# A change to a kernel

A Trainium2 kernel in raw Bass. Each change is traced through the code before it is run; then its result is given, and at the end why.

## The inputs

From the reference program:

~~~python
D_MODEL = 1024
BATCH = 1
SEQ = 256
DEPTH = 2
MEM_LEN = 256
N_MIXERS = 2
N_LAYERS_A = (DEPTH + 1) // 2
N_LAYERS_B = DEPTH // 2
MEM_HEADS = 4
MEM_HEAD_DIM = 128
MEM_W = MEM_HEADS * MEM_HEAD_DIM
CHUNK = 128
A_WIDTH = D_MODEL
A_GROUPS = 8
A_GROUP_DIM = A_WIDTH // A_GROUPS
MLA_HEADS = 8
Q_LORA = 512
KV_LORA = 256
NOPE_DIM = 128
ROPE_DIM = 64
V_DIM = 128
QK_DIM = NOPE_DIM + ROPE_DIM
ROPE_BASE = 10000.0
Q_BLOCK = 128
N_GROUPS = 4
EXPERTS_PER_GROUP = 8
N_EXPERTS = N_GROUPS * EXPERTS_PER_GROUP
TOP_K = 2
EXPERT_FF = 256
TOKEN_BLOCK = 2048
EPS = 1e-6
N_A_LAYERS = (DEPTH + 1) // 2
N_B_LAYERS = DEPTH // 2
HEAD_DIM = 64
ATTN_SCALE = HEAD_DIM ** -0.5
A_DILATED = ((128, 1), (512, 4), (2048, 16))
A_N_GROUPS = 3
A_HEADS_PER_GROUP = D_MODEL // HEAD_DIM
A_HEADS = A_N_GROUPS * A_HEADS_PER_GROUP
A_GROUP_WIDTH = A_HEADS_PER_GROUP * HEAD_DIM
A_IN_COLS = A_N_GROUPS * 3 * A_GROUP_WIDTH
B_HEADS = D_MODEL // HEAD_DIM
B_WIDTH = B_HEADS * HEAD_DIM
def setup_inputs(seed=0):
    out = dict(first_inputs(seed))
    for name, value in second_inputs(seed + 1).items():
        if name != "x":
            out[name + "_2"] = value
    return out
def setup_inputs(seed=0):
    import zlib
    import numpy as np
    out = dict(_drawn_inputs(seed))
    spreads = {}
    factors = {'mem_norm_g': 3.932,
     'mem_qn_g': 2.844,
     'mem_kn_g': 4.848,
     'b_q_norm_g': 5.319,
     'b_kv_norm_g': 2.891,
     'b_qn_g': 3.58,
     'b_kn_g': 3.843,
     'moe_b_group': 5.043,
     'moe_b_expert': 4.476,
     'b_ada_2': 2.771,
     'norm_mix_2': 8.0,
     'norm_ffn_2': 3.989,
     'rel_bias_2': 4.653,
     'a_q_norm_2': 8.0,
     'a_k_norm_2': 8.0,
     'b_f_bias_2': 41.877,
     'b_q_norm_2': 8.0,
     'b_k_norm_2': 8.0,
     'router_group_b_2': 8.0,
     'router_expert_b_2': 8.0}
    for name, (base, spread) in spreads.items():
        noise = np.random.default_rng([zlib.crc32(name.encode()), seed]).standard_normal(out[name].shape)
        drawn = base * np.exp(spread * noise) if base else spread * noise
        out[name] = __import__('jax').numpy.asarray(drawn.astype(out[name].dtype))
    for name, factor in factors.items():
        out[name] = (out[name] * factor).astype(out[name].dtype)
    return out
~~~

## The kernel

This version passes the check below. Parts that the changes do not touch are left out, as marked.

~~~python
from contextlib import ExitStack
import numpy as np
import concourse.bass as bass
from concourse import mybir
F32 = mybir.dt.float32
F32R = mybir.dt.float32r
I32 = mybir.dt.int32
U32 = mybir.dt.uint32
BF16 = mybir.dt.bfloat16
ALU = mybir.AluOpType
ACT = mybir.ActivationFunctionType
X = mybir.AxisListType.X
P = 128
T = 256
TT = T // P
D = 1024
KT = D // P
# ... lines 18 to 21 left out
FF = 256
PIECE = 2048
BANK = 512
S2 = 2 * T
# ... lines 26 to 32 stand in the diff
        self.base = 0
    def at(self, n):
        return self.sem, self.base + n
    def passed(self, n):
        self.base += n
class Stream:
    def __init__(self, ring, loaded, used):
        self.ring, self.loaded, self.used = ring, loaded, used
        self.size = ring.shape[1]
# ... lines 42 to 45 left out
    def add(self, aps):
        for ap in aps:
            n = ap.shape[1]
            at = self.place[-1][1] if self.place else 0
            if at + n > self.size:
# ... lines 51 to 56 left out
    def raw(self, i):
        lo, hi = self.place[i]
        return self.ring[:, lo:hi]
    def view(self, i, k):
        return self.raw(i).rearrange("p (k n) -> p k n", k=k)
    def landed(self, i):
        return self.loaded[i % len(self.loaded)], 16 * (i // len(self.loaded) + 1)
    def issue(self, nc, sp, used, upto=None):
        end = len(self.chunks) if upto is None else upto
        while self.issued < end and self.need[self.issued] <= used:
# ... lines 67 to 69 left out
            nc.sync.dma_start(self.raw(i), self.chunks[i]).then_inc(self.loaded[i % len(self.loaded)], 16)
# ... lines 71 to 73 left out
        self.sem, self.n = sem, 0
# ... lines 75 to 79 left out
    out, at = [], 0
# ... lines 81 to 85 left out
def build(nc, A, out, stop=99):
    ctx = ExitStack()
    with ctx:
        def sem(name):
            return ctx.enter_context(nc.semaphore(name))
# ... lines 91 to 96 left out
        def sbuf(stack, name, shape, dt=F32):
            uniq[0] += 1
            return stack.enter_context(nc.sbuf_tensor(f"{name}_{uniq[0]}", shape, dt))
# ... lines 100 to 106 left out
        PS = ctx.enter_context(nc.psum_tensor("PS", [P, 8, BANK], F32))
        ring = sbuf(ctx, "ring", [P, RING])
        chunk_used = sem("chunk_used")
        stream = Stream(ring, [sem(f"chunk_loaded{i}") for i in range(LOADS)], chunk_used)
# ... lines 111 to 134 left out
        def experts(name, n, aside=0):
# ... lines 136 to 154 left out
        hT = sbuf(ctx, "hT", [P, KT, T])
        catT = sbuf(ctx, "catT", [P, 12, T])
        ident = sbuf(ctx, "ident", [P, P])
# ... lines 158 to 182 left out
        mem_kv = sbuf(first_block, "mem_kv", [P, PIECE])
# ... lines 184 to 277 left out
        def norm_to_T(src, gain, shift, dst, keep=None, normed=False):
            with ExitStack() as st:
# ... lines 280 to 284 left out
                def _(act):
                    if not normed:
                        on_act(act)
                    for b in (0, 1):
                        act.wait_ge(*xt_ready.at(b + 1))
                        for k in (2 * b, 2 * b + 1):
                            nc.scalar.activation(dst[:, k, :], PS[:, b, (k % 2) * T:(k % 2 + 1) * T], ACT.Identity,
                                                 scale=gain[:, k:k + 1],
# ... lines 293 to 454 left out
        def head_rms(z, groups, hd, rows_scaled=True):
            with ExitStack() as st:
                junk = sbuf(st, "hjunk", [P, groups, hd])
# ... lines 458 to 474 left out
        def project_heads(srcT, first, jobs, aside=None):
# ... lines 476 to 821 left out
        def attention(heads, causal, key_bias=None, key_loaded=None, row_scale=None):
# ... lines 823 to 829 left out
            with ExitStack() as st:
# ... lines 831 to 923 left out
                def _(act):
                    for i in range(n + 2):
# ... lines 926 to 931 left out
                        if i < n:
# ... lines 933 to 935 left out
                            for t in range(TT):
                                for y in range(2):
                                    dst = p[:, i % 3, y, at[t]:at[t] + width[t]]
                                    src = PS[:, 2 * (i % 2) + y, at[t]:at[t] + width[t]] if key_bias is None else dst
                                    scale = -1.0 if key_bias is not None else 1.0 if row_scale is None else row_scale[:, t, 2 * i + y:2 * i + y + 1]
# ... lines 941 to 946 left out
        def dilated_attention(heads, bias, bias_load):
            n = len(heads) // 2
            with ExitStack() as st:
# ... lines 950 to 1037 left out
                def _(dve):
# ... lines 1039 to 1041 left out
                    def scale(i, t):
# ... lines 1043 to 1107 left out
        def place_dense_programs(name, eng):
            for n, (at, back, ahead_of_branch, bases, program) in enumerate(dense_programs[name]):
# ... lines 1110 to 1119 left out
        def moe(m, first, E, gain, shift, gate, then):
# ... lines 1121 to 1124 left out
            XB = ((0, 1, 2, 3), (4, 5, 6, 7))
            wr, br = router_weights(m)
# ... lines 1127 to 1137 stand in the diff
                lg = sbuf(st, "rl", [P, TT, C])
                el = sbuf(st, "el", [P, TT, E])
# ... lines 1140 to 1144 left out
                top = sbuf(st, "top", [P, TT, 8])
                top_at = sbuf(st, "top_at", [P, TT, 8], U32)
# ... lines 1147 to 1177 stand in the diff
                r_ready, c_ready = sig("router_ready"), sig("comb_ready")
                rank_made, rank_rows, rank_rows_taken = sig("rank_made"), sig("rank_rows"), sig("rank_rows_taken")
                exp_in, exp_out = sig("r_exp_in"), sig("r_exp_out")
                picks_ready, rank_ready = sig("picks_ready"), sig("rank_ready")
                gather_ready, xs_ready, xs_taken_act, xs_taken_dve = sig("gather_ready"), sig("xs_ready"), sig("xs_taken"), sig("xs_taken_dve")
# ... lines 1183 to 1186 left out
                ct_ready, ct_sb, c_stored = sig("combT_ready"), sig("combT_taken"), sig("comb_stored")
                gate_ready, up_ready, silu_ready = sig("gate_ready"), sig("up_ready"), sig("silu_ready")
                hid_ready, up_taken = sig("hid_ready"), sig("up_taken")
# ... lines 1190 to 1192 left out
                y_high, y_low, combined, y_ready = sig("y_high"), sig("y_low"), sig("y_combined"), sig("y_ready")
                y_gated, rows_gated = sig("y_gated"), sig("rows_gated")
                dense_down, comb_parts = sig("dense_down"), sig("comb_parts")
                x_added, out_stored = sig("x_added"), sig("out_stored")
                cb_loaded = [sig(f"cb_loaded{j}") for j in range(4)]
                block = st.enter_context(nc.Block())
                pieces = expert_pieces(E, aside)
                def piece(e, j):
# ... lines 1201 to 1211 stand in the diff
                    while n < len(pieces) and pieces[n] in gone:
                        n += 1
# ... lines 1214 to 1216 left out
                def window_of(eng, e, t):
                    return eng.value_load(table[0:1, t * E + e:t * E + e + 1], min_val=0, max_val=S2)
# ... lines 1219 to 1228 stand in the diff
                            c, t = n // TT, n % TT
                            sp.wait_ge(*x_added.at(n + 1))
                            nc.sync.dma_start(out[:, t, c * BANK:(c + 1) * BANK], x[:, t, c * BANK:(c + 1) * BANK]).then_inc(out_stored.sem, 16)
                        sp.wait_ge(*out_stored.at(16 * 2 * TT))
                @block.gpsimd
                def _(pool):
                    def padded(t):
                        return xsT[:].rearrange("p k t s -> p k (t s)")[:, :, t * HALF:S2 + 2 * HALF]
                    def first_windows(starts):
                        pool.wait_ge(*tail_zeroed.at(1))
                        for h in range(2):
                            ks = slice(4 * h, 4 * h + 4)
                            for q, at in enumerate(starts):
# ... lines 1242 to 1244 left out
                                nc.gpsimd.tensor_copy(xf[:, 0, ks, q * HALF:(q + 1) * HALF], padded(q // 2)[:, ks, bass.ds(at, HALF)]).then_inc(win_ready.sem, 1)
# ... lines 1246 to 1253 left out
                    def every_token(pool):
                        pool.wait_ge(*ct_sb.at(1))
                        nc.gpsimd.dma_start(A["comb_dram"][0:E, :], combT).then_inc(c_stored.sem, 16)
                        pool.wait_ge(*c_stored.at(16))
                        for e in range(E):
                            if e >= 4:
                                pool.wait_ge(*up_taken.at(e - 3))
                            nc.gpsimd.dma_start(cb[:, e % 4, :], A["comb_dram"][e:e + 1, :].to_broadcast([P, T])).then_inc(cb_loaded[e % 4].sem, 16)
# ... lines 1262 to 1266 left out
                    for i in range(1, NP):
# ... lines 1268 to 1270 left out
                        for q, at in enumerate(starts):
                            nc.gpsimd.tensor_copy(xf[:, i % 2, :, q * HALF:(q + 1) * HALF], padded(q // 2)[:, :, bass.ds(at, HALF)]).then_inc(win_ready.sem, 1)
                    for j in range(4):
                        nc.gpsimd.sem_inc(cb_loaded[j].sem, 16 * (E // 4))
                    nc.gpsimd.sem_inc(c_stored.sem, 16)
# ... lines 1276 to 1279 left out
                def _(pe):
# ... lines 1281 to 1294 left out
                    if gate is not None:
                        for k in range(KT):
                            last = nc.tensor.matmul(PS[:, 6 + k // 4, (k % 4) * P:(k % 4 + 1) * P],
                                                    gate[:, k:k + 1].to_broadcast([P, P]), ident[:], start=True, stop=True)
# ... lines 1299 to 1305 left out
                    for h in range(2):
                        for t in range(TT):
# ... lines 1308 to 1310 left out
                            elif t == 1 and gate is not None:
                                pe.wait_ge(*gate_taken.at(1))
# ... lines 1313 to 1319 stand in the diff
                        for j, column in enumerate(columns):
                            for t in range(TT):
                                last = nc.tensor.matmul(PS[t * WIN:(t + 1) * WIN, bank, j * P:(j + 1) * P],
                                                        sc[:, column, t:t + 1].to_broadcast([P, WIN]), ident[:], start=True, stop=True)
# ... lines 1324 to 1331 left out
                    def gate_up_all(e):
                        pe.wait_ge(*stream.landed(piece(e, 0)))
                        pe.wait_ge(*stream.landed(piece(e, 1)))
                        if e >= 2:
                            pe.wait_ge(*silu_ready.at(e - 1))
                            pe.wait_ge(*up_taken.at(e - 1))
                        for g, bank, done in ((0, 4, gate_ready), (1, 6, up_ready)):
                            for f2 in range(2):
                                for k in range(KT):
                                    last = nc.tensor.matmul(PS[:, bank + e % 2, f2 * T:(f2 + 1) * T], gate_up_weights(e, k)[:, g, f2 * P:(f2 + 1) * P],
                                                            h_again[:, k, :], start=k == 0, stop=k == KT - 1)
                            last.then_inc(done.sem, 1)
# ... lines 1344 to 1355 stand in the diff
                        for y in range(2):
                            pe.wait_ge(*stream.landed(piece(2 * i + y, half_of_k)))
# ... lines 1358 to 1363 left out
                        for k in range(4 * half_of_k, 4 * half_of_k + 4):
                            for q in range(4):
                                lanes = slice(q * HALF, (q + 1) * HALF)
                                last = nc.tensor.matmul(PS[lanes, 4 + i % 2, :].rearrange("p (g f) -> p g f", g=2),
                                                        xf[:, i % 2, k, lanes], gate_up_weights(2 * i + q % 2, k),
                                                        start=k == 0, stop=k == KT - 1)
                        last.then_inc((half_ready, z_ready)[half_of_k].sem, 1)
# ... lines 1371 to 1377 stand in the diff
                            pe.wait_ge(*down_landed(2 * i + y))
                        pe.wait_ge(*turn_taken.at(i + 1))
                        for c in halves:
                            if i:
                                pe.wait_ge(*(y_low if gate is None else y_gated).at(2 * (i - 1) + c + 1))
                            for f2 in range(2):
# ... lines 1384 to 1390 stand in the diff
                            pe.wait_ge(*rank_rows_taken.at(1))
                            pe.wait_ge(*weight_rows_taken.at(1))
                        pe.wait_ge(*back_ready.at(i + 1))
                        for c in range(2):
                            if i == NP - 1 and c == 1:
                                pe.wait_ge(*(y_high if gate is None else y_gated).at(2 * NP))
                                for t in range(TT):
                                    lanes = slice(t * WIN, (t + 1) * WIN)
                                    last = nc.tensor.matmul(PS[:, 2 * t + c, :], back[lanes, i % 2, :].bitcast(F32), last_rows[lanes],
                                                            start=False, stop=True, skip_group_check=True)
                                last.then_inc(y_ready.sem, 1)
# ... lines 1402 to 1408 left out
                            if i == NP - 1:
                                last.then_inc(y_ready.sem, 1)
                            elif c == 1:
                                last.then_inc(combined.sem, 1)
                    pe.wait_ge(*table_ready.at(1))
                    def every_token(pe):
# ... lines 1415 to 1426 left out
                        last.then_inc(ct_ready.sem, 1)
# ... lines 1428 to 1437 left out
                        pe.wait_ge(*ct_sb.at(1))
# ... lines 1439 to 1447 left out
                        nc.tensor.sem_inc(combined.sem, NP - 1)
                        pe.wait_ge(*dense_down.at(E))
                        nc.tensor.sem_inc(y_ready.sem, 2)
# ... lines 1451 to 1475 left out
                    nc.tensor.sem_inc(ct_ready.sem, 1)
                    nc.tensor.sem_inc(xt_ready.sem, 4)
                    if then == "store":
# ... lines 1479 to 1481 left out
                def _(act):
                    for t in range(TT):
                        nc.scalar.activation(junk, x[:, t, :], ACT.Square, accum_out=stat[:, 0, t:t + 1]).then_inc(sq_ready.sem, 1)
                        act.wait_ge(*sq_ready.at(t + 1))
                    act.wait_ge(*ms_ready.at(1))
# ... lines 1487 to 1493 stand in the diff
                    act.wait_ge(*exp_in.at(1))
                    nc.scalar.activation(eg[:], eg[:], ACT.Exp).then_inc(exp_out.sem, 1)
                    act.wait_ge(*exp_in.at(2))
                    nc.scalar.activation(sc[:, 5, :], sc[:, 4, :], ACT.Exp).then_inc(exp_out.sem, 1)
                    for h in range(2):
                        for t in range(TT):
                            b = 2 * h
                            act.wait_ge(*xs_ready.at(4 * h + 2 * t + 1))
                            for k in (2 * b, 2 * b + 1):
                                last = nc.scalar.activation(xsT[:, k, t, 0:T], PS[:, XB[t][b], (k % 2) * T:(k % 2 + 1) * T], ACT.Identity,
                                                            scale=gain[:, k:k + 1], bias=shift[:, k:k + 1] if shift is not None else 0.0)
                            last.then_inc(xs_taken_act.sem, 1)
                    def take_ranks_and_weights(act):
                        act.wait_ge(*rank_rows.at(1))
                        nc.scalar.copy(ranks, PS[:, 0, 0:T]).then_inc(rank_rows_taken.sem, 1)
                        act.wait_ge(*weight_rows.at(1))
                        nc.scalar.copy(weights, PS[:, 1, 0:T]).then_inc(weight_rows_taken.sem, 1)
                    act.wait_ge(*table_ready.at(1))
                    def every_token(act):
                        take_ranks_and_weights(act)
                        act.wait_ge(*ct_ready.at(1))
                        nc.scalar.copy(combT, PS[0:E, 4, 0:T]).then_inc(ct_sb.sem, 1)
                        for e in range(E):
                            act.wait_ge(*gate_ready.at(e + 1))
                            if e >= 2:
                                act.wait_ge(*hid_ready.at(e - 1))
                            nc.scalar.activation(sg[:, e % 2, :], PS[:, 4 + e % 2, :], ACT.Silu).then_inc(silu_ready.sem, 1)
# ... lines 1521 to 1525 left out
                    def high(i):
                        for c in range(2):
                            act.wait_ge(*down_ready.at(2 * i + c + 1))
                            if c == 1 and 2 * i + 1 >= aside:
# ... lines 1530 to 1537 stand in the diff
                            elif gate is None:
                                nc.scalar.activation(yk(i, 0, c), PS[:, 6 + c, :], ACT.Copy, scale=slot_w[:, i % 2, :]).then_inc(y_high.sem, 1)
                            else:
                                act.wait_ge(*y_gated.at(2 * i + c + 1))
                                nc.scalar.copy(yk(i, 0, c), gated[:, c, :]).then_inc(y_high.sem, 1)
                    nc.scalar.sem_inc(ct_sb.sem, 1)
                    nc.scalar.activation(stat[:, 2, 30:31], ones_f[:, 0:1], ACT.Silu)
                    take_ranks_and_weights(act)
                    for i in range(NP):
                        act.wait_ge(*half_ready.at(i + 1))
# ... lines 1548 to 1554 stand in the diff
                    nc.scalar.sem_inc(silu_ready.sem, E - NP)
                    nc.scalar.br(f"rejoin_act_{m}")
                    nc.switch_bb(f"rejoin_act_{m}", parent=before_branch)
                    if then != "store":
                        nc.scalar.activation(stat[:, 2, 30:31], ones_f[:, 0:1], ACT.Sqrt)
                    if then == "norm":
                        for n in range(2 * TT):
                            c, t = n // TT, n % TT
                            act.wait_ge(*x_added.at(n + 1))
                            nc.scalar.activation(junk[:, 0:BANK], x[:, t, c * BANK:(c + 1) * BANK], ACT.Square, accum_out=stat[:, 0, n:n + 1]).then_inc(sq_ready.sem, 1)
# ... lines 1565 to 1568 left out
                        nc.scalar.activation(x_normed[:, 1, :], x[:, 1, :], ACT.Copy, scale=rs[:, 1:2])
                    if then == "store":
# ... lines 1571 to 1573 left out
                def _(dve):
                    def b(a, n):
                        return a.unsqueeze(2).to_broadcast([P, TT, n])
                    def first_max(oh, val, mxv, n, tmp):
# ... lines 1578 to 1581 left out
                        dlink(nc.vector.tensor_tensor(oh, tmp, b(sc[:, 7, :], n), ALU.is_equal))
                    def mean(n):
                        dve.wait_ge(*sq_ready.at(n * TT))
                        nc.vector.tensor_scalar(stat[:, 1, 0:TT], stat[:, 0, 0:TT], 1.0 / D, EPS, ALU.mult, ALU.add).then_inc(ms_ready.sem, 1)
                    def take_xt(b):
                        dve.wait_ge(*xt_ready.at(b + 1))
                        nc.vector.tensor_tensor(hT[:, 2 * b:2 * b + 2, :], PS[:, b, :].rearrange("p (k t) -> p k t", k=2),
# ... lines 1589 to 1594 left out
                    nc.vector.reciprocal(rs, stat[:, 2, 0:TT]).then_inc(rs_ready.sem, 1)
                    if shift is not None:
                        dlink(nc.vector.tensor_tensor(bias_row[:], br[:, 0:C], PS[:, 5, 0:C], ALU.add))
                    brow = br[:, 0:C] if shift is None else bias_row[:]
# ... lines 1599 to 1605 stand in the diff
                    for t in range(TT):
                        dlink(nc.vector.scalar_tensor_tensor(lg[:, t, :], PS[:, 4, t * 64:t * 64 + C], rs[:, t:t + 1], brow, ALU.mult, ALU.add))
# ... lines 1608 to 1635 left out
                    for t in range(TT):
                        own = slot_no[:, t * T:(t + 1) * T]
                        dlink(nc.vector.tensor_scalar(tmp[:, 0:T], own, sc[:, 8, t:t + 1], None, ALU.is_equal))
                        nc.vector.scalar_tensor_tensor(gather[:, t, :], own, sc[:, 9, t:t + 1], tmp[:, 0:T], ALU.is_equal, ALU.add).then_inc(gather_ready.sem, 1)
# ... lines 1640 to 1643 left out
                    def take_gathered(h, t):
                        b = 2 * h + 1
                        dve.wait_ge(*xs_ready.at(4 * h + 2 * t + 2))
# ... lines 1647 to 1676 left out
                    def every_token(dve):
# ... lines 1678 to 1688 left out
                        for k in range(KT):
                            dve.wait_ge(*xt_taken.at(4 + k // 2 + 1))
                            nc.vector.tensor_tensor(h_again[:, k, :], h_again[:, k, :], PS[:, 6, 0:T], ALU.mult).then_inc(h_scaled.sem, 1)
                            dve.wait_ge(*h_scaled.at(k + 1))
                            nc.vector.tensor_scalar(h_again[:, k, :], h_again[:, k, :], shift[:, k:k + 1] if shift is not None else 0.0, None, ALU.add).then_inc(h_shifted.sem, 1)
                        for e in range(E):
# ... lines 1695 to 1700 left out
                            dve.wait_ge(*silu_ready.at(e + 1))
# ... lines 1702 to 1704 left out
                            nc.vector.tensor_tensor(hid[:, e % 2, :, :].rearrange("p f t -> p (f t)"), up[:, e % 2, :], sg[:, e % 2, :],
                                                    ALU.mult).then_inc(hid_ready.sem, 1)
                        dve.wait_ge(*dense_down.at(E))
                        nc.vector.sem_inc(chunk_used, 3 * E - aside - dense_used(E - 3))
# ... lines 1709 to 1713 left out
                        if gate is not None:
                            nc.vector.sem_inc(y_gated.sem, 2 * NP)
                            for t in range(TT):
                                ps = PS[:, 2 * t:2 * t + 2, :].rearrange("p b n -> p (b n)")
                                nc.vector.tensor_tensor(ps, ps, grow[:], ALU.mult).then_inc(rows_gated.sem, 1)
                    far_from_here("vector", f"every_product_{m}", f"rejoin_dve_{m}", every_token)
                    before_branch = nc.cur_bb
                    nc.vector.br_cond(fits(nc.vector) > 0, on_true=f"product_{m}", on_false=f"every_product_{m}")
# ... lines 1722 to 1728 stand in the diff
                    def slots(i):
                        if i == 0:
# ... lines 1731 to 1733 left out
                        nc.vector.tensor_scalar(picked[:], ranks, slot_of[:, i:i + 1], None, ALU.is_equal).then_inc(picked_ready.sem, 1)
                        dve.wait_ge(*picked_ready.at(i + 1))
                        nc.vector.tensor_tensor_reduce(weighed[:], picked[:], weights, 1.0, 0.0, ALU.mult, ALU.add,
                                                       slot_w[:, i % 2, :]).then_inc(slot_w_ready.sem, 1)
                        if i >= 2:
                            dve.wait_ge(*combined.at(i - 1))
                        nc.vector.tensor_tensor(back[:, i % 2, :], picked[:, 0:P], picked[:, P:2 * P], ALU.add).then_inc(back_ready.sem, 1)
                    def gate_rows(i, c):
# ... lines 1742 to 1745 left out
                        nc.vector.scalar_tensor_tensor(gated[:, c, :], PS[:, 6 + c, :], slot_w[:, i % 2, :], grow[:, c * BANK:(c + 1) * BANK],
                                                       ALU.mult, ALU.mult).then_inc(y_gated.sem, 1)
                    def low(i, c):
# ... lines 1749 to 1753 left out
                        else:
                            nc.vector.tensor_tensor(yk(i, 1, c), gated[:, c, :], high, ALU.subtract).then_inc(y_low.sem, 1)
# ... lines 1756 to 1775 left out
                    if gate is not None:
                        nc.vector.sem_inc(rows_gated.sem, TT)
                    nc.vector.sem_inc(hid_ready.sem, E - NP)
# ... lines 1779 to 1786 left out
                    if gate is not None:
                        dve.wait_ge(*rows_gated.at(TT))
                    for c in range(2):
                        dve.wait_ge(*y_ready.at(c + 1))
                        for t in range(TT):
                            r = x[:, t, c * BANK:(c + 1) * BANK]
                            nc.vector.tensor_tensor(r, r, PS[:, 2 * t + c, :], ALU.add).then_inc(x_added.sem, 1)
                    if then == "norm":
# ... lines 1795 to 1797 left out
                        nc.vector.scalar_tensor_tensor(stat[:, 1, 0:TT], stat[:, 0, 2:4], 1.0 / D, stat[:, 0, 4:6], ALU.mult, ALU.add).then_inc(ms_ready.sem, 1)
                        dve.wait_ge(*rt_ready.at(2))
                        nc.vector.reciprocal(rs, stat[:, 2, 0:TT]).then_inc(rs_ready.sem, 1)
                        dve.wait_ge(*rs_ready.at(2))
                        dve.wait_ge(*x_added.at(2 * TT))
                        nc.vector.tensor_scalar(x_normed[:, 0, :], x[:, 0, :], rs[:, 0:1], None, ALU.mult)
                    if then == "store":
                        nc.vector.br(block.end_bb)
                        place_dense_programs("vector", dve)
                for s in (gate_ready, up_ready, silu_ready, hid_ready, up_taken, dense_down):
# ... lines 1808 to 1814 left out
                norms = 2 if then == "norm" else 1
                for s, k in ((xt_ready, 8), (xt_taken, 8), (sq_ready, TT + (2 * TT if then == "norm" else 0)), (ms_ready, norms), (rt_ready, norms),
                             (rs_ready, norms), (xn_high, TT), (xn_low, TT), (gate_made, gate is not None), (gate_taken, gate is not None),
# ... lines 1818 to 1824 stand in the diff
        ang_ready, t_made, t_done = sig("ang_ready"), sig("bias_made"), sig("bias_done")
        def table_on_pe(pe):
# ... lines 1827 to 1859 left out
        def table_on_sp(sp):
            sp.wait_ge(*t_done.at(1))
            nc.sync.dma_start(A["bias_dram"], bm[:].unsqueeze(1).to_broadcast([48, 23, 384])).then_inc(bias_stored.sem, 16)
        table = {"tensor": table_on_pe, "vector": table_on_dve, "scalar": table_on_act, "sync": table_on_sp}
        def memory_keys():
            with ExitStack() as st:
                z = sbuf(st, "z_rows", [P, TT, 512])
                junk = sbuf(st, "junk", [P, D])
# ... lines 1868 to 1882 left out
                def _(pe):
# ... lines 1884 to 1896 left out
                    pe.wait_ge(*stream.landed(c_mem))
                    project(0, 0)
                    project(0, 1)
                    pe.wait_ge(*stream.landed(c_mem + 1))
# ... lines 1901 to 1920 left out
                def _(act):
# ... lines 1922 to 1929 left out
                    for b in range(2):
                        act.wait_ge(*turned.at(b + 1))
                        for k in (2 * b, 2 * b + 1):
                            nc.scalar.activation(hT[:, k, :], PS[:, b, (k % 2) * T:(k % 2 + 1) * T], ACT.Copy, scale=gain[:, k:k + 1]).then_inc(taken_act.sem, 1)
# ... lines 1934 to 1950 left out
                    nc.scalar.activation(junk[:], z[:].rearrange("p t n -> p (t n)"), ACT.Square).then_inc(squared.sem, 1)
# ... lines 1952 to 1966 left out
                def _(dve):
                    def row_factors(n, at):
                        dve.wait_ge(*summed.at(n))
                        nc.vector.tensor_scalar(stat[:, 1, at], stat[:, 0, at], 1.0 / D, EPS, ALU.mult, ALU.add).then_inc(meant.sem, 1)
# ... lines 1971 to 1973 left out
                    for b in range(2, 4):
                        dve.wait_ge(*turned.at(b + 1))
                        for k in (2 * b, 2 * b + 1):
                            nc.vector.tensor_scalar(hT[:, k, :], PS[:, b, (k % 2) * T:(k % 2 + 1) * T], gain[:, k:k + 1], None, ALU.mult).then_inc(taken_dve.sem, 1)
# ... lines 1978 to 2002 left out
        class MemoryPart:
# ... lines 2004 to 2072 left out
            def act_exp(self, act, i):
                act.wait_ge(*self.bias_ready.at(i + 1))
                for y in range(2):
                    for t in range(TT):
                        last = nc.scalar.activation(self.p[:, i, y, t * T:(t + 1) * T], self.banks(i)[:, y, t * T:(t + 1) * T], ACT.Exp,
                                                    scale=self.f[:, 2, 2 * i + y, t:t + 1], bias=self.mx[:, i, 1, y, t:t + 1],
# ... lines 2079 to 2121 left out
        if stop >= 1:
            with ExitStack() as st:
# ... lines 2124 to 2126 left out
                junk = memory.p[:, 0].rearrange("p y k -> p (y k)")
# ... lines 2128 to 2304 left out
        if stop >= 3:
            with ExitStack() as st:
# ... lines 2307 to 2313 left out
                with ExitStack() as s2:
# ... lines 2315 to 2325 left out
                    tmp = sbuf(s2, "rope_tmp", [P, 8, 32])
# ... lines 2327 to 2330 left out
                    rs = stat[:, 3, 0:TT]
# ... lines 2332 to 2724 left out
def kernel(**inputs):
# ... lines 2726 to 2730 left out
        parts, at = [], 0
# ... lines 2732 to 2758 left out
    for m in range(4):
        s, l = ("moe_w_", m) if m < 2 else ("w_", m - 2)
        e = "" if m < 2 else "_2"
        wg, wu, wd = (a[f"{s}{n}{e}"][l] for n in ("gate", "up", "down"))
        E = wg.shape[0]
# ... lines 2764 to 2788 left out
    col_at, at = {}, 0
    for name, part in col_parts:
# ... lines 2791 to 2801 left out
    A = {"col_at": col_at}
    arrays = {}
    for name, v in feeds.items():
        v = np.ascontiguousarray(v)
        arrays[f"in_{name}"] = v
        A[name] = nc.dram_tensor(f"in_{name}", v.shape, mybir.dt.from_np(v.dtype), kind="ExternalInput").ap()
    A["silu_dram"] = nc.dram_tensor("silu_dram", (1, D), F32).ap()
    A["comb_dram"] = nc.dram_tensor("comb_dram", (32, T), F32).ap()
    A["bias_dram"] = nc.dram_tensor("bias_dram", (48, 23, 384), F32).ap()
    A["cum_dram"] = nc.dram_tensor("cum_dram", (16, T), F32).ap()
# ... lines 2812 to 2817 left out
~~~

## The check

Each version is built for the chip and then run in the instruction-level simulator with its race detector on. The run must end, and the outputs must be finite and agree with the reference within bounds. A version can fail by a data race, a semaphore race, a deadlock, NaN or inf, wrong values, a read of memory that it has not written, or a refusal by the build. The simulator fills memory that was never written with NaN and refuses most reads of bytes that still belong to an earlier tile.

## Change 1, to the kernel above

~~~diff
--- before.py
+++ after.py
@@ -26,7 +26,7 @@
 HALF = 32
 WIN = 2 * HALF
 LIMIT = HALF
-ASIDE = (3, 4, 3, 3)
+ASIDE = (5, 6, 5, 5)
 class Signal:
     def __init__(self, sem):
         self.sem = sem
@@ -1127,11 +1127,14 @@
             with ExitStack() as st:
                 xsT = sbuf(st, "xsT", [P, KT, TT, T + HALF])
                 spare = catT[:].rearrange("p k t -> p (k t)")
-                weights = spare[:, 0:T]
-                ranks = spare[:, T:2 * T]
-                xf = spare[:, 2 * T:2 * T + 2 * KT * P].rearrange("p (b k s) -> p b k s", b=2, k=KT)
-                xn_split = sbuf(st, "xn_split", [P, 2, TT, D], F32R)
-                gather = sbuf(st, "gather", [P, TT, T], F32R)
+                xf = spare[:, 0:2 * KT * P].rearrange("p (b k s) -> p b k s", b=2, k=KT)
+                with ExitStack() as until_gathered:
+                    xn_low_rows = sbuf(until_gathered, "xn_low_rows", [P, TT, D], F32R)
+                    gather = sbuf(until_gathered, "gather", [P, TT, T], F32R)
+                late_down = sbuf(st, "late_down", [P, PIECE])
+                rank_rows_of = sbuf(st, "ranks_weights", [P, 2, T])
+                ranks, weights = rank_rows_of[:, 0], rank_rows_of[:, 1]
+                xn_split = [sbuf(st, "xn_split", [P, TT, D], F32R), xn_low_rows]
                 slot_of = sbuf(st, "slot_of", [P, NP])
                 picks = sbuf(st, "picks", [P, TT, E], BF16)
                 bias_row = sbuf(st, "bias_row", [P, C])
@@ -1147,31 +1150,47 @@
                 sc = sbuf(st, "rsc", [P, 12, TT])
                 tot = sbuf(st, "tot", [P, 2, 64])
                 table = sbuf(st, "table", [P, 65], I32)
-                hr = sbuf(st, "hidden_rows", [P, 2, 2, FF])
+                hr = sbuf(st, "hidden_rows", [P, 2, FF])
                 hs = sbuf(st, "hidden_cols", [P, 2, 2, P])
-                tmp = picked = sbuf(st, "picked", [P, T])
-                weighed = sbuf(st, "weighed", [P, T])
+                beside = spare[:, 2 * KT * P:12 * T]
+                if m < 2:
+                    picked, weighed = sbuf(st, "picked", [P, T])[:], sbuf(st, "weighed", [P, T])[:]
+                    half_down = [beside, sbuf(st, "half_down", [P, PIECE // 2])[:]]
+                else:
+                    picked, weighed = beside[:, 0:T], beside[:, T:2 * T]
+                    split_down = sbuf(st, "split_down", [P, 2, PIECE // 2])
+                    half_down = [split_down[:, f2, :] for f2 in range(2)]
+                tmp = picked
                 comb = weighed[:, 0:TT * E].rearrange("p (t e) -> p t e", t=TT)
                 back = sbuf(st, "back", [P, 2, P], F32R)
                 slot_w = sbuf(st, "slot_w", [P, 2, 1])
                 aside = ASIDE[m]
                 first_down = sbuf(st, "first_down", [P, 2, PIECE])
-                aside_at = [first_down[:, 0, :], first_down[:, 1, :], hT[:].rearrange("p k t -> p (k t)"), mem_kv[:]][0:aside]
-                h_again = spare[:, 2 * T:2 * T + KT * T].rearrange("p (k t) -> p k t", k=KT)
+                late = aside - 1
+                whole = [first_down[:, 0, :], first_down[:, 1, :], hT[:].rearrange("p k t -> p (k t)"), mem_kv[:]]
+                aside_at = [[w] for w in whole[0:4 if m == 1 else 3]]
+                aside_at += [half_down]
+                aside_at += [[late_down[:]]]
+                aside_loads = 16 * sum(len(w) for w in aside_at)
+                h_again = spare[:, 0:KT * T].rearrange("p (k t) -> p k t", k=KT)
                 down_loaded = sig("first_down_loaded")
                 rs = stat[:, 3, 0:TT]
                 gated = sbuf(st, "gated_rows", [P, 2, BANK]) if gate is not None else None
-                last_rows = gated[:, 1, :] if gate is not None else hr[:, NP % 2].rearrange("p j f -> p (j f)")
+                last_rows = gated[:, 1, :] if gate is not None else xf[:, NP % 2].rearrange("p k s -> p (k s)")[:, 0:BANK]
                 highs = 2 * NP if gate is None else 2 * NP - 1
                 def yk(i, part, c):
-                    return xn_split[:, i % 2, part, c * BANK:(c + 1) * BANK]
+                    return xn_split[home_of(i)][:, part, c * BANK:(c + 1) * BANK]
+                def home_of(i):
+                    return i % 2 if i > late // 2 else 0
+                def home_left(i):
+                    return max([j + 1 for j in range(i) if home_of(j) == home_of(i)], default=0)
                 flat = xsT[:].rearrange("p k t s -> p (k t s)")
                 sg = flat[:, 0:1024].rearrange("p (b n) -> p b n", b=2)
                 up = flat[:, 1024:2048].rearrange("p (b n) -> p b n", b=2)
                 hid = flat[:, 2048:3072].rearrange("p (b f t) -> p b f t", b=2, f=2)
                 cb = flat[:, 3072:4096].rearrange("p (j t) -> p j t", j=4)
                 combT = flat[0:E, 4096:4096 + T]
-                junk = xn_split[:, 1, 0]
+                junk = xn_split[1][:, 0]
                 xt_ready, xt_taken = sig("xt_ready"), sig("xt_taken")
                 sq_ready, ms_ready, rt_ready, rs_ready = sig("sq_ready"), sig("ms_ready"), sig("rt_ready"), sig("rs_ready")
                 xn_high, xn_low, gate_made, gate_taken = sig("xn_high"), sig("xn_low"), sig("gate_made"), sig("gate_taken")
@@ -1201,11 +1220,13 @@
                     return first + pieces.index((e, j))
                 def gate_up_weights(e, k):
                     return stream.raw(piece(e, k // 4)).rearrange("p (g k f) -> p g k f", g=2, k=4)[:, :, k % 4, :]
-                def down_weights(e):
-                    w = aside_at[e] if e < aside else stream.raw(piece(e, 2))
-                    return w.rearrange("p (k f) -> p k f", k=2)
+                def down_weights(e, f2):
+                    if e < aside:
+                        w = aside_at[e]
+                        return w[f2] if len(w) == 2 else w[0][:, f2 * D:(f2 + 1) * D]
+                    return stream.raw(piece(e, 2))[:, f2 * D:(f2 + 1) * D]
                 def down_landed(e):
-                    return down_loaded.at(16 * aside) if e < aside else stream.landed(piece(e, 2))
+                    return down_loaded.at(aside_loads) if e < aside else stream.landed(piece(e, 2))
                 def dense_used(e):
                     gone = {(i, j) for i in range(min(e + 2, E)) for j in (0, 1)} | {(i, 2) for i in range(e + 1)}
                     n = 0
@@ -1219,10 +1240,14 @@
                 @block.sync
                 def _(sp):
                     stream.issue(nc, sp, first)
-                    for e in sorted(range(aside), key=lambda e: e == 2):
+                    for e in sorted(range(aside), key=lambda e: (e == late, e == 2)):
                         if e == 2:
                             sp.wait_ge(*r_ready.at(1))
-                        nc.sync.dma_start(aside_at[e], A[f"moe{m}"][e][:, 2 * PIECE:3 * PIECE]).then_inc(down_loaded.sem, 16)
+                        elif e == late:
+                            sp.wait_ge(*xs_ready.at(KT))
+                        size = PIECE // len(aside_at[e])
+                        for j, w in enumerate(aside_at[e]):
+                            nc.sync.dma_start(w, A[f"moe{m}"][e][:, 2 * PIECE + j * size:2 * PIECE + (j + 1) * size]).then_inc(down_loaded.sem, 16)
                     stream.issue(nc, sp, first + 3 * E - aside)
                     if then == "store":
                         for n in range(2 * TT):
@@ -1313,7 +1338,7 @@
                             for b in (2 * h, 2 * h + 1):
                                 for k in (2 * b, 2 * b + 1):
                                     for part in range(2):
-                                        last = nc.tensor.matmul(PS[:, XB[t][b], (k % 2) * T:(k % 2 + 1) * T], xn_split[:, part, t, k * P:(k + 1) * P], gather[:, t, :],
+                                        last = nc.tensor.matmul(PS[:, XB[t][b], (k % 2) * T:(k % 2 + 1) * T], xn_split[part][:, t, k * P:(k + 1) * P], gather[:, t, :],
                                                                 start=part == 0, stop=part == 1)
                                 last.then_inc(xs_ready.sem, 1)
                     def rows_by_half(bank, columns):
@@ -1344,12 +1369,11 @@
                     def down_all(e):
                         pe.wait_ge(*hid_ready.at(e + 1))
                         pe.wait_ge(*down_landed(e))
-                        wd = down_weights(e)
                         for f2 in range(2):
                             for t in range(TT):
                                 for c in range(2):
                                     last = nc.tensor.matmul(PS[:, 2 * t + c, :], hid[:, e % 2, f2, t * P:(t + 1) * P],
-                                                            wd[:, f2, c * BANK:(c + 1) * BANK], start=False,
+                                                            down_weights(e, f2)[:, c * BANK:(c + 1) * BANK], start=False,
                                                             stop=e == E - 1 and f2 == 1, skip_group_check=True)
                         last.then_inc(dense_down.sem, 1)
                     def gate_up(i, half_of_k):
@@ -1371,7 +1395,7 @@
                     def turn(i):
                         pe.wait_ge(*hid_ready.at(i + 1))
                         for f2 in range(2):
-                            last = nc.tensor.transpose(PS[:, 4 + i % 2, f2 * P:(f2 + 1) * P], hr[:, i % 2, 1, f2 * P:(f2 + 1) * P], ident[:])
+                            last = nc.tensor.transpose(PS[:, 4 + i % 2, f2 * P:(f2 + 1) * P], hr[:, i % 2, f2 * P:(f2 + 1) * P], ident[:])
                         last.then_inc(turned.sem, 1)
                     def down(i, halves=(0, 1)):
                         for y in range(2):
@@ -1384,7 +1408,7 @@
                                 for q in range(4):
                                     lanes = slice(q * HALF, (q + 1) * HALF)
                                     last = nc.tensor.matmul(PS[lanes, 6 + c, :], hs[:, i % 2, f2, lanes],
-                                                            down_weights(2 * i + q % 2)[:, f2, c * BANK:(c + 1) * BANK], start=f2 == 0, stop=f2 == 1)
+                                                            down_weights(2 * i + q % 2, f2)[:, c * BANK:(c + 1) * BANK], start=f2 == 0, stop=f2 == 1)
                             last.then_inc(down_ready.sem, 1)
                     def combine(i):
                         if i == 0:
@@ -1487,7 +1511,7 @@
                     nc.scalar.activation(stat[:, 2, 0:TT], stat[:, 1, 0:TT], ACT.Sqrt).then_inc(rt_ready.sem, 1)
                     act.wait_ge(*rs_ready.at(1))
                     for t in range(TT):
-                        nc.scalar.activation(xn_split[:, 0, t], x[:, t, :], ACT.Copy, scale=rs[:, t:t + 1]).then_inc(xn_high.sem, 1)
+                        nc.scalar.activation(xn_split[0][:, t], x[:, t, :], ACT.Copy, scale=rs[:, t:t + 1]).then_inc(xn_high.sem, 1)
                     if gate is not None:
                         act.wait_ge(*gate_made.at(1))
                         nc.scalar.copy(grow[:], PS[:, 6:8, :].rearrange("p b n -> p (b n)")).then_inc(gate_taken.sem, 1)
@@ -1530,8 +1554,8 @@
                                 nc.scalar.sem_inc(chunk_used, 2 if 2 * i >= aside else 1)
                             if c == 0:
                                 act.wait_ge(*slot_w_ready.at(i + 1))
-                                if i >= 2:
-                                    act.wait_ge(*combined.at(i - 1))
+                                if home_left(i):
+                                    act.wait_ge(*combined.at(home_left(i)))
                             if i == NP - 1 and c == 1:
                                 if gate is None:
                                     nc.scalar.activation(last_rows, PS[:, 6 + c, :], ACT.Copy, scale=slot_w[:, i % 2, :]).then_inc(y_high.sem, 1)
@@ -1548,7 +1572,7 @@
                         nc.scalar.sem_inc(chunk_used, 2)
                         act.wait_ge(*z_ready.at(i + 1))
                         nc.scalar.sem_inc(chunk_used, 2)
-                        nc.scalar.activation(hr[:, i % 2, 0, :], PS[:, 4 + i % 2, 0:FF], ACT.Silu).then_inc(silu_ready.sem, 1)
+                        nc.scalar.activation(hr[:, i % 2, :], PS[:, 4 + i % 2, 0:FF], ACT.Silu).then_inc(silu_ready.sem, 1)
                         if i:
                             high(i - 1)
                     high(NP - 1)
@@ -1599,7 +1623,7 @@
                     dve.wait_ge(*rs_ready.at(1))
                     for t in range(TT):
                         dve.wait_ge(*xn_high.at(t + 1))
-                        nc.vector.scalar_tensor_tensor(xn_split[:, 1, t], x[:, t, :], rs[:, t:t + 1], xn_split[:, 0, t].bitcast(F32),
+                        nc.vector.scalar_tensor_tensor(xn_split[1][:, t], x[:, t, :], rs[:, t:t + 1], xn_split[0][:, t].bitcast(F32),
                                                        ALU.mult, ALU.subtract).then_inc(xn_low.sem, 1)
                     dve.wait_ge(r_loaded.sem, 32 * (m + 1))
                     dve.wait_ge(*r_ready.at(1))
@@ -1722,7 +1746,7 @@
                     nc.switch_bb(f"product_{m}", parent=before_branch)
                     def hidden(i):
                         dve.wait_ge(*silu_ready.at(i + 1))
-                        nc.vector.tensor_tensor(hr[:, i % 2, 1, :], PS[:, 4 + i % 2, FF:2 * FF], hr[:, i % 2, 0, :], ALU.mult).then_inc(hid_ready.sem, 1)
+                        nc.vector.tensor_tensor(hr[:, i % 2, :], PS[:, 4 + i % 2, FF:2 * FF], hr[:, i % 2, :], ALU.mult).then_inc(hid_ready.sem, 1)
                     def take_turned(i):
                         dve.wait_ge(*turned.at(i + 1))
                         nc.vector.tensor_copy(hs[:, i % 2].rearrange("p f s -> p (f s)"), PS[:, 4 + i % 2, 0:FF]).then_inc(turn_taken.sem, 1)
@@ -1818,7 +1842,7 @@
                              (r_ready, 1), (c_ready, 1), (comb_parts, 2), (rank_made, 1), (rank_rows, 1), (exp_in, 2), (exp_out, 2), (picks_ready, 1),
                              (rank_ready, 1), (gather_ready, TT), (xs_ready, KT), (xs_taken_act, KT // 2), (xs_taken_dve, KT // 2),
                              (weight_made, 1), (weight_rows, 1), (weight_rows_taken, 1), (rank_rows_taken, 1), (offsets_made, 1), (windows_known, 1), (table_ready, 1), (tail_zeroed, 1), (lanes_ready, 8), (rs_rows, 1), (h_scaled, KT), (h_shifted, KT),
-                             (ct_ready, 1), (ct_sb, 1), (c_stored, 16), (y_ready, 2), (x_added, 2 * TT), (combined, NP - 1), (y_gated, 2 * NP if gate is not None else 0), (rows_gated, TT if gate is not None else 0), (down_loaded, 16 * aside), (out_stored, 16 * 2 * TT if then == "store" else 0)):
+                             (ct_ready, 1), (ct_sb, 1), (c_stored, 16), (y_ready, 2), (x_added, 2 * TT), (combined, NP - 1), (y_gated, 2 * NP if gate is not None else 0), (rows_gated, TT if gate is not None else 0), (down_loaded, aside_loads), (out_stored, 16 * 2 * TT if then == "store" else 0)):
                     s.passed(int(k))
                 for s in cb_loaded:
                     s.passed(16 * (E // 4))
~~~

### Trace

**Step 1. Hunks in order.**
- `ASIDE` grows to (5, 6, 5, 5).
- `xf` moves to `spare[0:2048]`. `xn_low_rows` and `gather` are allocated and released. `late_down` and `ranks_weights` follow. `xn_split` becomes a list.
- `hr` loses a dimension. `picked` and `weighed` are AP views. `half_down`, `aside_at`, `last_rows`, `yk`, `home_of`, `home_left` and `junk` change.
- `down_weights(e, f2)` changes and `down_landed` uses `aside_loads`.
- SP loads in a new order, with a wait on `xs_ready.at(KT)`.
- PE operands are renamed in gather, `down_all`, `turn` and `down`.
- ACT: `xn_split[0]`, a `home_left` wait, and Silu into `hr[:, i % 2, :]`.
- DVE: `xn_split[1]`, and an in-place product in `hr`. The closing count of `down_loaded` changes.

**Step 2. Lists and counts.** For m = 0, 2, 3, `aside_at` has three whole buffers, then `half_down`, then `late_down`: five, with late = 4. For m = 1 it has four whole buffers and two more: six, with late = 5. Loads are 1+1+1+2+1 = 6, so 96; for m = 1, 7, so 112. The SP loop issues one DMA of 16 per entry, and `s.passed` takes the same number. `size` is 2048 or 1024, and a half covers `f2*D:(f2+1)*D` of the piece, which `w[f2]` returns. The `beside` slice is 2048:3072, width 1024. Shapes agree.

**Step 3. Bytes under two names.** `xn_low_rows` is 2·1024·4 = 8192 bytes and `gather` 2048. `late_down` is 8192 and `ranks_weights` 2048. With stack release, `late_down` lies on `xn_low_rows` and `ranks_weights` on `gather`. Can the late DMA overwrite rows that PE still reads? The gather loop increments `xs_ready` twice per (h, t), eight in all, and SP waits for 8. The last gather matmul has then completed, and the ACT and DVE writers precede it through PE's waits. That overwrite is ordered.

**Step 4. ACT copying ranks onto `gather`.** ACT's last own wait on `xs_ready` is `xs_ready.at(4+2+1)` = 7, which leaves the eighth group still reading `gather[:, 1, :]`. Is that enough? ACT then waits `rank_rows.at(1)`. The issuing lines are partly left out, but `rows_by_half` is defined after the gather loop, and rank rows land in bank 0, which gather group (0, 0) used. The Trainium skill's TensorE page says that MATMULs complete in program order, so a rank increment behind the loop covers group eight. The first suspicion does not hold for `ranks`, which lies on `gather[:, 0, :]`, last read by the sixth group; for `weights`, on `gather[:, 1, :]`, it holds only against the wait at 7, and the later wait carries it.

**Step 5. First use of home 1.** `late // 2` is 2 for late 4 and 5. Homes: i = 0, 1, 2 → 0; 3 → 1; 4 → 0; 5 → 1; 15 → 1. `late_down` is read by `down(2)` only (expert 4 or 5). `high(3)` writes home 1 after `down_ready.at(7)`, raised by `down(3)` behind `down(2)` on PE. The read is over. For home 0 at i = 0, `down_ready.at(1)` is behind every gather matmul.

**Step 6. Reuse of homes.** `home_left(1)` = 1, (2) = 2, (3) = 0, (4) = 3, (5) = 4, (6) = 5, (15) = 14. `high(1)` waits for `combine(0)`, `high(2)` for `combine(1)`, and from 4 on it is the old `combined.at(i - 1)`. No rows are overwritten while unread, and for low rows `high` is an operand in `low`, so DVE follows ACT.

**Step 7. Can the tighter waits lock?** `high(1)` needs `combine(0)`, and `down(2)` needs `y_low` of pair 1. PE must therefore issue `combine(0)` before `down(2)`, likewise `combine(1)` before `down(3)`. The PE main loop (1451 to 1475) is left out. `combine(0)` itself needs the low rows of pair 0, already required by `down(1)`, and `back_ready.at(1)` from `slots(0)`, which has no `combined` wait. An order of `down(i)`, `combine(i - 1)` is free of a cycle; a one-pair later combine would lock. The printed lines do not settle it, so this stays a residual risk.

**Step 8. One `hr` slot for Silu and product.** Earlier `turn` read part 1 only. Now ACT's Silu(i) overwrites what `turn(i - 2)` reads. ACT waits `z_ready.at(i + 1)`, raised by `gate_up(i, 1)`. That matmul writes bank 4 + i % 2, where `turn(i - 2)` put its transposes, so it has to stand behind that turn. For i = 2: turn(0) in bank 4, then gate_up(2), then z_ready 3, then Silu into slot 0. The PE order protects the slot. DVE's product takes one PSUM input and one SBUF input, with output equal to input index by index, after `silu_ready`; that is legal.

**Step 9. `last_rows`.** Without a gate it is `xf[:, 0]` flattened, columns 0:512 (there E = 32 and NP = 16). The last reader of `xf[:, 0]` is `gate_up(14)`, and pair 15 uses `xf[:, 1]`. ACT writes after `down_ready.at(32)`. It is F32 beside `back...bitcast(F32)`, so the dtypes match.

**Step 10. `catT` layout.** `xf` and `h_again` end at 2048, and `beside` starts there. For m < 2 the half-piece DMA goes there at once, with the previous block's readers already finished if the Block ends in a barrier; in this block the printed users of `spare` stay below 2048. For m ≥ 2, `picked` and `weighed` take 2048:2560 and `split_down` is its own tile. `comb` needs at most 64 of 256 columns. The `[:]` on an AP is an ordinary slice.

**Step 11. SP order.** Order for m = 0: 0, 1, 3, then 2 after `r_ready`, then 4 after `xs_ready` 8; then the stream. For m = 1: 0, 1, 3, 4, 2, 5. Gather reads no stream chunk, so the delayed stream cannot hold it. `down(0)` waits for 96, which includes the late load; SP's condition precedes it on PE. `hT` keeps its `r_ready` guard.

**Step 12. Stream credits.** Aside 5: pair 2 has 2i+1 = 5 ≥ 5 and 4 < 5, so it adds 1. Aside 6: pair 2 adds nothing, pair 3 adds 2. The totals of down chunks are 27 and 26, equal to 32 − aside. The dense path uses `3 * E - aside - dense_used(E - 3)`, from the same list.

**Step 13. `junk` and the dense path.** `junk` is `xn_split[1][:, 0]`. In the last norm its columns 0:512 equal `yk(15, 0, 0)`, read before `y_ready.at(1)`, while combine's c = 1 reads 512:1024. In the dense path `late_down` is last read before `dense_down.at(E)`, which PE awaits before `y_ready`.

**Step 14. Space.** m < 2: 24 KiB becomes 26; m ≥ 2: 28, and 4 KiB of growth there is small. The total cannot be formed from the printed lines.

**Step 15. Forecast.** No certain fault was found. The remaining risks are the combine order of step 7 and space. The riskiest new access is the late DMA over `xn_low_rows`, closed by `sp.wait_ge(*xs_ready.at(KT))`, with `home_of` keeping pairs 0 to 2 away from it. A pass is expected.

Verdict before the run: it passes the check (chance of passing: 77 in 100).

### Result

The version passed the check. It also gave the right result on a Trainium2 chip.

## Why change 1 passed

A near version failed with a semaphore race:

~~~text
SemaphoreRace: PE (I-6415) waits for semaphore $172 first_down_loaded >= 272, which can be met by SP (I-4989) (incremented it to 176), SP (I-4990) (incremented it to 192), SP (I-4991) (incremented it to 208), SP (I-4992) (incremented it to 224), SP (I-4993) (incremented it to 240), SP (I-4994) (incremented it to 256), SP (I-4995) (incremented it to 272) and also by SP (I-4994) (incremented it to 256), SP (I-4995) (incremented it to 272), SP (I-4996) (incremented it to 288), SP (I-4998) (incremented it to 304), SP (I-4999) (incremented it to 320), SP (I-5001) (incremented it to 336), SP (I-5002) (incremented it to 352): on hardware the wait may pass after either.
~~~

From that version to this one:

~~~diff
--- before.py
+++ after.py
@@ -1169,7 +1169,8 @@
                 late = aside - 1
                 whole = [first_down[:, 0, :], first_down[:, 1, :], hT[:].rearrange("p k t -> p (k t)"), mem_kv[:]]
-                aside_at = [[w[:, 0:PIECE // 2], w[:, PIECE // 2:PIECE]] for w in whole[0:4 if m == 1 else 3]]
+                aside_at = [[w] for w in whole[0:4 if m == 1 else 3]]
                 aside_at += [half_down]
-                aside_at += [[late_down[:, 0:PIECE // 2], late_down[:, PIECE // 2:PIECE]]]
+                aside_at += [[late_down[:]]]
+                aside_loads = 16 * sum(len(w) for w in aside_at)
                 h_again = spare[:, 0:KT * T].rearrange("p (k t) -> p k t", k=KT)
                 down_loaded = sig("first_down_loaded")
@@ -1222,8 +1223,9 @@
                 def down_weights(e, f2):
                     if e < aside:
-                        return aside_at[e][f2]
+                        w = aside_at[e]
+                        return w[f2] if len(w) == 2 else w[0][:, f2 * D:(f2 + 1) * D]
                     return stream.raw(piece(e, 2))[:, f2 * D:(f2 + 1) * D]
                 def down_landed(e):
-                    return down_loaded.at(32 * aside) if e < aside else stream.landed(piece(e, 2))
+                    return down_loaded.at(aside_loads) if e < aside else stream.landed(piece(e, 2))
                 def dense_used(e):
                     gone = {(i, j) for i in range(min(e + 2, E)) for j in (0, 1)} | {(i, 2) for i in range(e + 1)}
@@ -1244,6 +1246,7 @@
                         elif e == late:
                             sp.wait_ge(*xs_ready.at(KT))
-                        for f2 in range(2):
-                            nc.sync.dma_start(aside_at[e][f2], A[f"moe{m}"][e][:, 2 * PIECE + f2 * D:2 * PIECE + (f2 + 1) * D]).then_inc(down_loaded.sem, 16)
+                        size = PIECE // len(aside_at[e])
+                        for j, w in enumerate(aside_at[e]):
+                            nc.sync.dma_start(w, A[f"moe{m}"][e][:, 2 * PIECE + j * size:2 * PIECE + (j + 1) * size]).then_inc(down_loaded.sem, 16)
                     stream.issue(nc, sp, first + 3 * E - aside)
                     if then == "store":
@@ -1840,5 +1843,5 @@
                              (rank_ready, 1), (gather_ready, TT), (xs_ready, KT), (xs_taken_act, KT // 2), (xs_taken_dve, KT // 2),
                              (weight_made, 1), (weight_rows, 1), (weight_rows_taken, 1), (rank_rows_taken, 1), (offsets_made, 1), (windows_known, 1), (table_ready, 1), (tail_zeroed, 1), (lanes_ready, 8), (rs_rows, 1), (h_scaled, KT), (h_shifted, KT),
-                             (ct_ready, 1), (ct_sb, 1), (c_stored, 16), (y_ready, 2), (x_added, 2 * TT), (combined, NP - 1), (y_gated, 2 * NP if gate is not None else 0), (rows_gated, TT if gate is not None else 0), (down_loaded, 16 * aside), (out_stored, 16 * 2 * TT if then == "store" else 0)):
+                             (ct_ready, 1), (ct_sb, 1), (c_stored, 16), (y_ready, 2), (x_added, 2 * TT), (combined, NP - 1), (y_gated, 2 * NP if gate is not None else 0), (rows_gated, TT if gate is not None else 0), (down_loaded, aside_loads), (out_stored, 16 * 2 * TT if then == "store" else 0)):
                     s.passed(int(k))
                 for s in cb_loaded:
~~~

The likeliest place to break was the shared count `down_loaded`, because the pieces no longer cost one DMA each. In the passing version one number, `aside_loads`, serves `down_landed` and `s.passed`, and it is taken from the same `aside_at` lists that the SP loop walks. Block 0 issues 6 DMAs, 96, and the base moves by 96. Block 1 issues 7, so PE waits for 96 + 112 = 208, the last value reached.

The near version issued two DMAs per piece and waited at `32 * aside`, but advanced the base by `16 * aside`. Block 0 raised the semaphore to 160 while the base became 80. Block 1, with aside 6, waited for 80 + 192 = 272, while its 12 DMAs count from 176 to 352. Those are the message's numbers.

The deciding rule is in the message and in the Trainium skill's DMA page: DMAs in flight on one semaphore finish independently, so an intermediate value does not tell which bytes landed. Only the full total does. The kernel before the change was protected by one DMA per piece, which made `16 * aside` exact. The near version on a chip: not run; by that page PE could likely read weights that had not landed.

The trace in hindsight. The forecast was right. Step 2 decided it: 96 and 112 were matched between issue and `s.passed`, though base plus offset for block 1 (208) was not formed.

Step 5 is false in "`late_down` is read by `down(2)` only": on the dense path `down_all(late)` reads it too. In blocks with a gate, step 7's "`down(2)` needs `y_low` of pair 1" is not the direct wait of that line: the line is `(y_low if gate is None else y_gated)`. For the same reason "already required by `down(1)`" does not rest on that line for the low rows in those blocks.

Step 13 is false in "combine's c = 1 reads 512:1024" for the last pair: under `if i == NP - 1 and c == 1` PE multiplies `last_rows`, which lies in `gated` or in `xf[:, 0]`. The conclusion that the last norm may write `junk[:, 0:BANK]` is unaffected by this.

Steps 7 and 8 rest on the left-out PE main loop, step 10 on a barrier at the block's end, and step 14 had no total. The pass settles combine order and space for the build and the checked input; the chip run gave the right result as well.

To carry over. When a change alters how many DMAs feed a semaphore whose base is carried from block to block, recount increments issued, the value waited for and the base advance together, and carry them into the second block.
